# A change to a kernel

A Trainium2 kernel in Tile. Each change is traced through the code before it is run; then its result is given, and at the end why.

## The inputs

From the reference program:

~~~python
D_MODEL = 1024
BATCH = 1
SEQ = 1024
DEPTH = 2
PLE_DIM = 256
N_EVEN = (DEPTH + 1) // 2
N_ODD = DEPTH // 2
A_WIDTH = D_MODEL // 2
A_GROUPS = 4
A_GROUP_DIM = A_WIDTH // A_GROUPS
A_CHUNK = 128
B_HEADS = 4
B_HEAD_DIM = (D_MODEL // 2) // B_HEADS
B_WIDTH = B_HEADS * B_HEAD_DIM
B_CONV = 4
B_CHUNK = 64
C_HEADS = 8
C_HEAD_DIM = D_MODEL // (2 * C_HEADS)
C_VALUE_DIM = 2 * C_HEAD_DIM
Q_BLOCK = 128
D_FF = 4 * D_MODEL
EVEN_IN = 2 * A_WIDTH + 4 * B_WIDTH + 2 * B_HEADS
NORM_EPS = 1e-6
RES_SCALE = 0.5
kernel_name = 'hybrid_gmlp_gdn_diffattn_trunk'
_drawn_inputs = setup_inputs
def setup_inputs(seed: int = 0) -> dict:
    key = jax.random.key(seed)
    ks = jax.random.split(key, 32)
    f32 = jnp.float32
    def normal(k, shape, scale):
        return jax.random.normal(k, shape, f32) * scale
    def gain(k, shape):
        return 1.0 + 0.1 * jax.random.normal(k, shape, f32)
    dt = jnp.exp(jax.random.uniform(ks[9], (N_EVEN, B_HEADS), f32,
                                    minval=math.log(1e-3), maxval=math.log(1e-1)))
    return {
        'x': normal(ks[0], (BATCH, SEQ, D_MODEL), 1.0),
        'p': normal(ks[1], (DEPTH, BATCH, SEQ, PLE_DIM), 1.0),
        'ln_mix_e': gain(ks[2], (N_EVEN, D_MODEL)),
        'w_in_e': normal(ks[3], (N_EVEN, D_MODEL, EVEN_IN), D_MODEL ** -0.5),
        'gmlp_v_gain': gain(ks[4], (N_EVEN, A_WIDTH)),
        'gmlp_ws': normal(ks[5], (N_EVEN, A_GROUPS, A_CHUNK, A_CHUNK), A_CHUNK ** -0.5),
        'gmlp_bs': gain(ks[6], (N_EVEN, A_GROUPS, A_CHUNK)),
        'gdn_conv': normal(ks[7], (N_EVEN, B_CONV, 3 * B_WIDTH), B_CONV ** -0.5),
        'gdn_a_log': jnp.log(jax.random.uniform(ks[8], (N_EVEN, B_HEADS), f32, minval=1.0, maxval=16.0)),
        'gdn_dt_bias': dt + jnp.log(-jnp.expm1(-dt)),
        'gdn_out_gain': gain(ks[10], (N_EVEN, B_HEAD_DIM)),
        'w_out_e': normal(ks[11], (N_EVEN, A_WIDTH + B_WIDTH, D_MODEL), (A_WIDTH + B_WIDTH) ** -0.5 * RES_SCALE),
        'ln_mix_o': gain(ks[12], (N_ODD, D_MODEL)),
        'w_qkv_o': normal(ks[13], (N_ODD, D_MODEL, 3 * C_HEADS * C_VALUE_DIM), D_MODEL ** -0.5),
        'attn_q_gain': gain(ks[14], (N_ODD, C_HEAD_DIM)),
        'attn_k_gain': gain(ks[15], (N_ODD, C_HEAD_DIM)),
        'diff_lambda': normal(ks[16], (N_ODD, 4, C_HEAD_DIM), 0.1),
        'attn_sub_gain': gain(ks[17], (N_ODD, C_VALUE_DIM)),
        'w_out_o': normal(ks[18], (N_ODD, C_HEADS * C_VALUE_DIM, D_MODEL), (C_HEADS * C_VALUE_DIM) ** -0.5 * RES_SCALE),
        'ln_mlp': gain(ks[19], (DEPTH, D_MODEL)),
        'w_mlp1': normal(ks[20], (DEPTH, D_MODEL, D_FF), D_MODEL ** -0.5),
        'w_mlp2': normal(ks[21], (DEPTH, D_FF, D_MODEL), D_FF ** -0.5 * RES_SCALE),
        'ln_ple': gain(ks[22], (DEPTH, D_MODEL)),
        'w_ple_gate': normal(ks[23], (DEPTH, D_MODEL, D_MODEL), D_MODEL ** -0.5),
        'w_ple_proj': normal(ks[24], (DEPTH, PLE_DIM, D_MODEL), PLE_DIM ** -0.5 * RES_SCALE),
    }
def setup_inputs(seed=0):
    import zlib
    import numpy as np
    out = dict(_drawn_inputs(seed))
    spreads = {}
    factors = {'gmlp_v_gain': 3.496,
     'attn_q_gain': 3.067,
     'attn_k_gain': 3.262,
     'ln_ple': 5.002,
     'diff_lambda': 3.143}
    for name, (base, spread) in spreads.items():
        noise = np.random.default_rng([zlib.crc32(name.encode()), seed]).standard_normal(out[name].shape)
        drawn = base * np.exp(spread * noise) if base else spread * noise
        out[name] = __import__('jax').numpy.asarray(drawn.astype(out[name].dtype))
    for name, factor in factors.items():
        out[name] = (out[name] * factor).astype(out[name].dtype)
    return out
~~~

## The kernel

This version passes the check below. Parts that the changes do not touch are left out, as marked.

~~~python
import contextlib
import functools
import itertools
import math
from contextlib import ExitStack
import concourse.bass as bass
import concourse.tile as tile
from concourse import mybir
from concourse.masks import make_identity
F32 = mybir.dt.float32
F32R = mybir.dt.float32r
AF = mybir.ActivationFunctionType
# ... lines 13 to 16 left out
P = 128
D = 1024
S = 1024
KT = D // P
NT = S // P
# ... lines 22 to 41 left out
class Ordered:
# ... lines 43 to 46 left out
    def start(self, lag):
        self.lag, self.last, self.before = lag, None, [None] * lag
        self.floor = None
    def slot(self):
        self.before.append(self.last)
    def behind(self, inst, mark):
        self.tc.add_manual_dep(inst.ins, mark, mybir.DependencyInfo(mybir.DependencyClass.NoSync, mybir.DependencyReason.DATA), reason="order of issue")
    def _next(self, inst):
        self.mark = inst.ins.name
        if self.floor:
            self.behind(inst, self.floor)
# ... lines 58 to 61 left out
        elif self.before[-self.lag] is not None:
            self.behind(inst, self.before[-self.lag].name)
    def matmul(self, *a, **k):
        self._next(self.engine.matmul(*a, **k))
    def transpose(self, *a, **k):
        self._next(self.engine.transpose(*a, **k))
class Weight:
# ... lines 69 to 71 left out
        self.tiles = []
        self.pieces = -(-nk // per)
    def split(self, upto=None):
        while len(self.tiles) < min(upto or self.pieces, self.pieces):
            if len(self.raws) == len(self.tiles):
                self.load()
            self.tiles.append(self.T.parts(self.raws[len(self.tiles)], self.lo_engine))
    def load(self):
        ks = slice(len(self.raws) * self.per, min(self.nk, (len(self.raws) + 1) * self.per))
        raw = self.T.raw(ks.stop - ks.start, self.m)
        for ap, c in self.srcs:
            self.T.nc.sync.dma_start(raw[:, :, c : c + ap.shape[1]], ap.rearrange("(k p) m -> p k m", p=P)[:, ks])
        self.raws.append(raw)
    def at(self, k, cols=slice(None)):
# ... lines 86 to 89 left out
class Trunk:
    def __init__(self, tc, ctx):
# ... lines 92 to 95 left out
        self.hp = ctx.enter_context(tc.tile_pool(name="hs", bufs=1))
        ctx.enter_context(tc.tile_pool(name="gap", bufs=1)).tile([P, 8], F32, name="gap")
        self.tp = ctx.enter_context(tc.tile_pool(name="tmp", bufs=TB))
        self.sp = ctx.enter_context(tc.tile_pool(name="small", bufs=2))
        self.rp = ctx.enter_context(tc.tile_pool(name="region", bufs=1))
        self.ps = ctx.enter_context(tc.tile_pool(name="ps", bufs=2, space=PSUM))
        self.wide = ("mm",)
        self.dp = ctx.enter_context(tc.tile_pool(name="dram", bufs=1, space=DRAM))
# ... lines 104 to 114 left out
        self.hs = [None, None]
    def nm(self, s):
        self.n += 1
        return f"{s}_{self.n}"
# ... lines 119 to 121 left out
    def slot(self, tag, shape, dt=F32, name="s"):
        return self.rp.tile(shape, dt, tag=tag, name=self.nm(name))
    def aux(self, shape, tag, name):
        return self.ps.tile(shape, F32, tag=tag, name=self.nm(name))
# ... lines 126 to 128 left out
    def aux_ps(self):
        return self.aux([P, HT], "aux", "aux")
    def raw(self, n, m):
        return self.wp.tile([P, n, m], F32, tag="raw", name=self.nm("raw"), bufs=RB)
    def parts(self, raw, lo_engine):
        hi, lo = (self.wp.tile(list(raw.shape), F32R, tag="w", name=self.nm("w"), bufs=WB) for _ in range(2))
# ... lines 135 to 161 left out
    def mm3(self, ps, a, b, first, last, more=False):
        mm = functools.partial(self.pe.matmul, skip_group_check=more)
        mm(ps, lhsT=a[0], rhs=b[0], start=first, stop=False)
        mm(ps, lhsT=a[0], rhs=b[1], start=False, stop=False)
        mm(ps, lhsT=a[1], rhs=b[0], start=False, stop=last)
    def new_hs(self):
        self.hs_new = [[None] * KT, [None] * KT]
        self.sqs = [None, None]
# ... lines 170 to 172 left out
    def split(self, src, hi, lo, lo_engine=None):
        inst = self.nc.scalar.copy(hi, src)
        mark = self.casts.pop(0) if self.casts else None
        if mark:
            self.pe.behind(inst, mark)
        inst = (lo_engine or self.nc.vector).tensor_tensor(lo, src, f32(hi), ALU.subtract)
        if self.first_lo:
            self.pe.behind(inst, self.first_lo)
            self.first_lo = None
        self.split_mark = inst.ins.name
        return hi, lo
    def put_h(self, k, half, h, gain):
        nc = self.nc
        hi, lo = self.hs_parts(half, k)
        self.hi_mark = nc.scalar.activation(hi, h, AF.Copy, scale=gain).ins.name
        nc.vector.scalar_tensor_tensor(lo, h, gain, f32(hi), ALU.mult, ALU.subtract)
        self.hs_new[half][k] = (hi, lo)
    def add_square(self, half, h):
        nc = self.nc
        if self.sqs[half] is None:
            self.sqs[half] = self.sp.tile([P, HT], F32, tag=f"sqs{half}", name=self.nm("sqs"), bufs=1)
            nc.scalar.activation(self.sqs[half], h, AF.Square)
        else:
            sq = self.tmp()
            nc.scalar.activation(sq, h, AF.Square)
            nc.vector.tensor_tensor(self.sqs[half], self.sqs[half], sq, ALU.add)
# ... lines 199 to 208 stand in the diff
            nc.vector.tensor_scalar(ms, pt[:, 0:4], 1.0 / D, EPS, ALU.mult, ALU.add)
        r = self.sp.tile([P, 4], F32, tag=f"r{half}", name=self.nm("r"))
        nc.gpsimd.tensor_tensor(r, ms, self.mhalf[:, 0:4], ALU.pow)
        rb = None
        if rows and far:
            d = self.dp.tile([4, P], F32, name=self.nm("rd"))
            nc.sync.dma_start(d.rearrange("t p -> p t"), r)
            rb = self.sp.tile([P, HT], F32, tag=f"rb{half}", name=self.nm("rb"), bufs=1)
            nc.sync.dma_start(rb, d.rearrange("t p -> (t p)").partition_broadcast(P))
        elif rows:
            pb = self.aux_ps()
            for t in range(4):
                self.pe.matmul(pb[:, t * P : (t + 1) * P], lhsT=r[:, t : t + 1].to_broadcast([P, P]), rhs=self.ident, start=True, stop=True)
            rb = self.sp.tile([P, HT], F32, tag=f"rb{half}", name=self.nm("rb"), bufs=1)
            nc.scalar.copy(rb, pb)
        return r, rb
    def mlp(self, x, x_tags, gain, w1, w2, gain_next, h_dram, p, last):
        nc = self.nc
        NCH = 8
        x11, x21, x12, x22 = x[0][0:4], x[0][4:], x[1][0:4], x[1][4:]
        b11, b21 = self.hs_new[0][0:4], self.hs_new[0][4:]
# ... lines 230 to 235 left out
        def operands():
            t3 = []
            for k in range(4):
# ... lines 239 to 241 left out
                t3.append(self.split(x12[k], *self.hs_parts(1, k)))
            t2 = large(("A4", "A5"))
# ... lines 244 to 257 left out
        gd = [[self.dp.tile([2, P, HT], F32, name=self.nm("gd")) for _ in range(NCH)] for _ in range(7)]
# ... lines 259 to 261 left out
        def block(c, r, k):
            out = []
            for i in range(2):
                out.append(self.raw(2, 256))
# ... lines 266 to 268 left out
        def product(raws, b, ps=None):
            a = [self.parts(raw, nc.vector) for raw in raws]
            new = not ps
            ps = ps or [self.mm_ps() for _ in range(2)]
            for i in range(2):
                for k in range(4):
                    self.mm3(ps[i], [y[:, k % 2, i * P : (i + 1) * P] for y in a[k // 2]], b[k], new and k == 0, k == 3, not new)
                marks.append(self.pe.mark)
# ... lines 277 to 313 left out
        def work():
            g12, g21, g22 = (tiles((f"c{8 + 2 * i}", f"c{9 + 2 * i}"), "g") for i in range(3))
            v, g2 = ([self.sp.tile([P, HT], F32, tag=f"{n}{h}", name=self.nm("v"), bufs=1) for n in ("sqs", "rb")] for h in range(2))
# ... lines 317 to 322 left out
        def combine(c, g11, g12, g21, g22, g2):
            for i in range(2):
                tt(g2[i], g11[i], g12[i], ALU.add)
            save(6, c, g2)
            for i in range(2):
                tt(g22[i], g22[i], g2[i], ALU.subtract)
                tt(g21[i], g21[i], g2[i], ALU.subtract)
            save(4, c, g22)
            save(5, c, g21)
# ... lines 332 to 336 left out
        def rest(c):
# ... lines 338 to 360 left out
            combine(c, g11, g12, g21, g22, g2)
# ... lines 362 to 369 left out
        def chained(c):
# ... lines 371 to 394 left out
            combine(c, g11, g12, g21, g22, g2)
        away = {c: self.dp.tile([4, P, HT], F32, name=self.nm("away")) for c in (2, 3, 4)}
        front(0)
        self.pe.floor = marks[0]
        self.rb[1] = self.rms(1, self.sqs_last)[1]
        self.pe.floor = None
# ... lines 401 to 415 left out
        accs = [self.slot(f"A{i}", [P, 4, HT], F32, "acc") for i in range(4)]
# ... lines 417 to 449 left out
        def product2(n, ps, new=False, beside={}):
            for kt in range(NK):
# ... lines 452 to 464 left out
                marks.append(self.pe.mark)
        def add(m0, h, ps, done=lambda m, h: None):
# ... lines 467 to 477 left out
        x, y = ([self.mm_ps() for _ in range(4)] for _ in range(2))
# ... lines 479 to 490 left out
        y = [self.mm_ps() for _ in range(4)]
        rms = {6: lambda: self.take_hs(0, rows=not last, far=True)}
        if last:
            product2(4, y, True)
            add(4, 1, y, put)
            x = [self.mm_ps() for _ in range(4)]
            product2(2, x, True, rms)
            self.mlp_mark = self.pe.mark
            add(0, 1, x, square)
        else:
            product2(2, y, True)
            add(0, 1, y, put)
            product2(4, x, False, rms)
            self.mlp_mark = self.pe.mark
            add(4, 1, x, put)
        self.hs[1] = self.hs_new[1]
        return acc, pT
    def split_p(self, p):
        nc = self.nc
        hi = self.slot("A4", [P, 2, S], F32R, "phi")
        lo = self.slot("A5", [P, 2, S], F32R, "plo")
# ... lines 512 to 524 left out
        raw = self.tmp().rearrange("p (k m) -> p k m", k=2)
# ... lines 526 to 531 left out
    def ple(self, pT, acc, wg, wpj, gain_next, h_dram):
        nc = self.nc
        gates = []
        def close():
            h, m, ps = gates.pop(0)
            pp = self.aux_ps()
# ... lines 538 to 544 left out
            nc.vector.scalar_tensor_tensor(acc[m][h], t2, 0.5, acc[m][h], ALU.mult, ALU.add)
            nc.sync.dma_start(h_dram[m, :, h * HT : (h + 1) * HT], acc[m][h])
            self.add_square(h, acc[m][h])
        hs, rb, sqs = list(self.hs), list(self.rb), self.sqs[1]
        self.new_hs()
        for h in range(2):
            for j in range(4):
                w = self.weight(wg[:, j * 256 : (j + 1) * 256], KT, 256)
                for ml in range(2):
                    m = 2 * j + ml
                    ps = self.mm_ps()
                    for k in range(KT):
                        self.mm3(ps, w.at(k, slice(ml * P, (ml + 1) * P)), hs[h][k], k == 0, k == KT - 1)
                    n = KT * h + m
                    if n == 0:
                        wq = [self.weight_p(wpj, i) for i in range(4)]
                    if n == 2:
                        rb[1] = self.rms(1, sqs, far=True)[1]
                    while len(gates) > (n < 3):
                        close()
                    gates.append((h, m, ps))
# ... lines 566 to 572 stand in the diff
        R = range(4)
        a11, a12, a22 = self.hs[0][0:4], self.hs[0][4:], self.hs[1][4:]
        v_dram = self.dp.tile([NT, P, D], F32, name="v_dram")
        def tt(out, a, b, op):
            nc.vector.tensor_tensor(out, a, b, op)
            return out
        def raw(j, l, k):
            t = self.raw(1, HT)
            c0 = 2 * D + l * HT
            nc.sync.dma_start(t[:, 0], w_qkv[(4 * j + k) * P : (4 * j + k + 1) * P, c0 : c0 + HT])
            return t[:, 0]
        def ring():
            return self.wp.tile([P, 1, HT], F32R, tag="w", name=self.nm("w"), bufs=WB)[:, 0]
        def right(make):
            return [self.split(make(k), ring(), ring()) for k in R]
        def place(tag):
            if tag[0] == "A":
                t = self.slot(tag, [P, 4, HT], F32R, "s")
                return [t[:, k] for k in R]
            return [self.slot(f"c{k}", [P, HT], F32R, "s") for k in R]
        def left(tags, ts):
# ... lines 594 to 598 left out
        def banks():
            return [self.mm_ps() for _ in R]
        def product(ps, a, b, new=False):
# ... lines 602 to 607 left out
        def store(i, l, q, t):
            nc.sync.dma_start(v_dram[4 * i + q, :, l * HT : (l + 1) * HT], t)
        def close(i, l, ps, plus=None):
            for q in R:
                t = self.tmp()
                f = r[i][:, q : q + 1]
                if plus is None:
                    nc.scalar.activation(t, ps[q], AF.Copy, scale=f)
                else:
                    nc.vector.scalar_tensor_tensor(t, ps[q], f, plus[q], ALU.mult, ALU.add)
                store(i, l, q, t)
        b11 = right(lambda k: raw(0, 0, k))
        t1 = [self.slot(f"c{8 + k}", [P, HT], F32, "t1") for k in R]
        t2 = [self.slot(f"c{4 + k}", [P, HT], F32, "t2") for k in R]
        for k in R:
            tt(t1[k], raw(0, 1, k), raw(0, 0, k), ALU.subtract)
        x, y = banks(), banks()
        u = [self.slot(t, [P, HT], F32, "u") for t in ("c12", "c13", "d0")]
        u.append(self.sp.tile([P, HT], F32, tag="rb0", name=self.nm("u"), bufs=1))
        product(x, a11, b11, True)
        copies(u, x, 0)
        b21 = right(lambda k: raw(1, 0, k))
        for k in R:
            tt(t2[k], t1[k], raw(1, 1, k), ALU.subtract)
        product(y, a12, b21, True)
        close(0, 0, y, u)
        for k in R:
            nc.scalar.activation(acc[k][1], acc[k][1], AF.Copy, scale=gain[:, k : k + 1])
            scaled(acc[4 + k][1], 4 + k, 1, acc[k][1], ALU.add)
        s1, s2, s3, s4 = ([acc[m + k][h] for k in R] for m, h in ((4, 1), (0, 0), (0, 1), (4, 0)))
        for k in R:
            scaled(s3[k], k, 0, s3[k], ALU.subtract)
            scaled(s2[k], k, 0, s1[k], ALU.subtract)
        for k in R:
            scaled(s4[k], 4 + k, 0, s2[k], ALU.add)
# ... lines 643 to 648 stand in the diff
        t = [self.slot(f"c{8 + k}", [P, HT], F32, "t") for k in R]
        product(y, s1s, t1s, True)
        copies(t, y, 1)
        def make_t3(k):
            b = raw(1, 1, k)
            return tt(b, b, raw(0, 1, k), ALU.subtract)
        s3s = left(("A4", "A5"), s3)
        t3s = right(make_t3)
        product(x, s3s, t3s)
        close(1, 1, x, t)
        s4s = left(("A3", "A2"), s4)
        b22 = right(lambda k: raw(1, 1, k))
        product(y, s4s, b22)
        close(0, 1, y, u)
        t4s = right(lambda k: tt(t2[k], t2[k], raw(1, 0, k), ALU.add))
        product(x, a22, t4s)
        close(1, 0, x)
        return v_dram
    def ple_out(self, pT, acc, gain, wg, wpj, out):
        nc = self.nc
        o = out.rearrange("(t p) f -> p t f", p=P)
        rh = self.sp.tile([P, NT], F32, tag="rh", name=self.nm("rh"))
        nc.vector.tensor_scalar(rh[:, 0:4], self.r[0], 0.5, None, ALU.mult)
        a11, a12, a22 = self.hs[0][0:4], self.hs[0][4:], self.hs[1][4:]
# ... lines 673 to 683 left out
        def right(n, make):
            b = []
            for k in R:
# ... lines 687 to 689 left out
                else:
                    hi, lo = (self.wp.tile([P, 1, HT], F32R, tag="w", name=self.nm("w"), bufs=WB)[:, 0] for _ in range(2))
                b.append(self.split(src, hi, lo))
# ... lines 693 to 695 left out
        def weight_p(l):
            ws = []
            for k in range(2):
# ... lines 699 to 705 left out
                ws.append(self.split(t[:, 0], hi, lo))
            return ws
        def product(q, a, b, ps=None):
            new = ps is None
# ... lines 710 to 713 left out
        def projected(i, q, wp, cols=slice(0, HT)):
            pp = self.aux_ps()
# ... lines 716 to 725 left out
        def gate(i, q, ps, plus, cols=slice(0, HT)):
            y = self.tmp()
            if plus is not None:
# ... lines 729 to 732 left out
        def put(i, l, q, y, pp, pt, cols=slice(0, HT)):
# ... lines 734 to 743 left out
        u.append(self.sp.tile([P, HT], F32, tag="sqs0", name=self.nm("u"), bufs=1))
        for q in range(3):
            nc.scalar.copy(u[q], pss[q])
        r = self.rms(1, self.sqs[1], rows=False)[0]
        nc.vector.tensor_scalar(rh[:, 4:8], r, 0.5, None, ALU.mult)
        u.append(self.sp.tile([P, HT], F32, tag="sqs1", name=self.nm("u"), bufs=1))
# ... lines 750 to 771 left out
        for q in R:
            ps = product(q, a22, t4s)
            w.append(self.slot(f"c{8 + q}", [P, HT], F32, "w"))
# ... lines 775 to 801 left out
        for q in R:
            pss.append(product(q, s1s, t1s))
# ... lines 804 to 810 left out
        self.pe.floor = self.pe.mark
        pt = transposed(0, 1, 3)
        for y, cols in zip(ys, halves):
            put(0, 1, 3, y, projected(0, 3, wp, cols), pt, cols)
        self.pe.floor = None
    def idle(self, n):
        for _ in range(n):
            self.pe.matmul(self.unread, lhsT=self.ident, rhs=self.ident, start=True, stop=True)
    def load_x(self, rows, half, gain, h_dram, first_gain=None):
# ... lines 820 to 826 left out
        def squares(i, u):
            for t in (2 * u, 2 * u + 1):
                inst = nc.scalar.activation(junk[:, t % 2], rows[t][:, i * HT : (i + 1) * HT], AF.Square, accum_out=ss[:, i, t : t + 1])
# ... lines 830 to 832 left out
        def turn(k, ps, ts):
            for t in ts:
                self.pe.transpose(ps[:, t * P : (t + 1) * P], rows[t][:, k * P : (k + 1) * P], self.ident)
# ... lines 836 to 838 left out
        if not half:
            early = [bank(0), bank(1)]
            for ts, n in ((range(2), WAIT[0]), (range(2, 4), WAIT[1])):
                for k in range(2):
                    turn(k, early[k], ts)
                self.pe.floor = self.pe.mark
                if first_gain:
                    first_gain()
                    self.pe.floor = self.pe.mark
                    first_gain = None
                self.idle(n)
                self.pe.floor = self.pe.mark
        for k in range(KT):
            if early:
                ps = early.pop(0)
            else:
# ... lines 855 to 858 left out
                self.pe.floor = None
            self.put_h(k, half, ps, gain[:, k : k + 1])
            his.append(self.hi_mark)
            if not half and k in (1, 3, 5):
                self.casts.append(self.hi_mark)
            late.append((k, ps))
# ... lines 865 to 869 left out
        with contextlib.nullcontext() if half else self.tc.high_priority(EARLY):
            for i in range(0 if half else 4):
                squares(i // 2, i % 2)
            ms = self.sp.tile([P, 4], F32, tag="ms", name=self.nm("ms"))
            nc.vector.tensor_tensor(ms, ss[:, 0], ss[:, 1], ALU.add)
            nc.vector.tensor_scalar(ms, ms, 1.0 / D, EPS, ALU.mult, ALU.add)
            self.take_hs(half, ms, far=half == 1)
# ... lines 877 to 879 left out
    def attn_consts(self, q_gain, k_gain, lam, sub_gain, lam_init):
# ... lines 881 to 886 left out
        for hd in range(8):
            nc.vector.tensor_scalar(qg[:, hd : hd + 1], qg[:, 7:8], 2.0 ** (hd + 1), None, ALU.mult)
# ... lines 889 to 905 left out
    def attention(self, w_qkv, v_dram, w_out, gain_next, h_dram):
        nc = self.nc
        NB = NT
        hs, r = list(self.hs), list(self.r)
        self.mixed = [[None] * KT, [None] * KT]
        al = self.slot("B", [P, S], F32, "al")
        inst = nc.gpsimd.iota(al, pattern=[[1, S]], base=-(S - P), channel_multiplier=-1, allow_small_or_imprecise_dtypes=True)
        self.pe.behind(inst, self.mlp_mark)
        nc.gpsimd.affine_select(al, al, pattern=[[-1, S]], base=S - P, channel_multiplier=1, compare_op=ALU.is_ge, fill=-1.0e30)
        e2 = self.sp.tile([P, NT], F32, tag="rh", name="e2")
# ... lines 916 to 922 left out
        def proj(label, srcs, t2s, evac):
            def units(w):
                for t2 in t2s:
                    ps = self.mm_ps()
                    for i in range(2):
                        h, c = tok(2 * t2 + i)
                        for k in range(KT):
                            self.mm3(ps[:, 256 * i : 256 * (i + 1)], [x[:, c] for x in hs[h][k]], w.at(k), k == 0, k == KT - 1)
# ... lines 931 to 935 left out
        def proj_qk(hd, qk):
            def evac(t2, ps):
                if not qk:
                    qk.append([self.slot(f"c{2 * (hd % 2) + i}", [P, 4, P], F32, "q") for i in range(2)])
                    qk.append([self.slot(f"c{4 + i}", [P, 4, P], F32, "k") for i in range(2)])
                sq = self.tmp()
                nc.scalar.activation(sq, ps, AF.Square)
                ss = self.sp.tile([P, 2, 4], F32, tag="ss", name=self.nm("ss"))
                nc.vector.tensor_reduce(ss, sq.rearrange("p (t g d) -> p t g d", t=2, g=4), AX.X, ALU.add)
                nc.gpsimd.tensor_tensor(ss, ss, e2[:, 2 * t2 : 2 * t2 + 2].unsqueeze(2).to_broadcast([P, 2, 4]), ALU.add)
                f = self.sp.tile([P, 8], F32, tag="ssf", name=self.nm("ssf"))
                nc.gpsimd.tensor_tensor(f, ss.rearrange("p t g -> p (t g)"), self.mhalf[:, 0:8], ALU.pow)
                def scale():
                    for i in range(2):
                        nc.vector.tensor_tensor(
                            qk[i][t2 // 2][:, 2 * (t2 % 2) : 2 * (t2 % 2) + 2, :].rearrange("p t (g d) -> p t g d", d=64),
                            ps.rearrange("p (t i g d) -> p t i g d", t=2, i=2, d=64)[:, :, i],
                            f.rearrange("p (t i g) -> p t i g", t=2, i=2)[:, :, i].unsqueeze(3).to_broadcast([P, 2, 2, 64]), ALU.mult)
                return scale
            return proj(f"qk{hd}", [w_qkv[:, i * D + hd * P : i * D + (hd + 1) * P] for i in range(2)], range(4), evac)
        half = (slice(0, 64), slice(64, P))
# ... lines 957 to 965 stand in the diff
        def begin(hd):
            qk = qks[hd]
            ks = self.slot(f"A{2 + hd % 2}", [P, 2, S], F32R, "ks")
            def put_k(hf):
                pt = self.aux([P, HT], "tr", "tr")
                for t in range(4):
                    self.pe.transpose(pt[:, t * P : (t + 1) * P], qk[1][hf][:, t, :], self.ident)
                for r in range(2):
                    own, other = half[r], half[1 - r]
                    dst = ks[:, r, hf * HT : (hf + 1) * HT]
                    nc.scalar.activation(dst[own], pt[own], AF.Copy, scale=self.kg[own])
                    nc.vector.scalar_tensor_tensor(dst[other], pt[own], self.kg[own], f32(dst[own]), ALU.mult, ALU.subtract)
            def put_q(b2):
                pt = self.aux([P, HT], "tr", "tr")
                for i in range(2):
                    self.pe.transpose(pt[:, i * P : (i + 1) * P], qk[0][b2 // 2][:, 2 * (b2 % 2) + i, :], self.ident)
                qh = self.slot(f"c{11 + b2 % 2}", [P, 2, 2 * P], F32R, "qh")
                ql = qlow[b2 % 2]
                for r in range(2):
                    own, other = half[r], half[1 - r]
                    g = self.qg[own, hd : hd + 1]
                    nc.scalar.activation(qh[own, r], pt[own, 0 : 2 * P], AF.Copy, scale=g)
                    nc.scalar.activation(qh[other, r], pt[own, 0 : 2 * P], AF.Copy, scale=g)
                    nc.vector.scalar_tensor_tensor(ql[own, r], pt[own, 0 : 2 * P], g, f32(qh[own, r]), ALU.mult, ALU.subtract)
                return qh, ql
            put_k(0)
            heads[hd] = [ks, put_k, put_q, put_q(0)]
        class Block:
# ... lines 994 to 1000 stand in the diff
                        self.sp.tile([P, NB], F32, tag="osq", name=self.nm("osq"))]
                me.sums, me.osq = heads[hd][4:6]
                me.nm = self.sp.tile([P, 2, 2], F32, tag="nm", name=self.nm("nm"))
            def logits(me, r):
                hd, b, n, nm, lg = me.hd, me.b, me.n, me.nm, me.lg[r]
                ks, _, _, (qh, ql) = heads[hd][:4]
                qs = slice((b % 2) * P, (b % 2 + 1) * P)
                nch = (n + HT - 1) // HT
                u0 = (NB - 1 - b) * P
                for c in range(nch):
                    k0, k1 = c * HT, min(n, (c + 1) * HT)
                    ps = self.aux([P, HT], next(qk_tag), "qk")
                    self.pe.matmul(ps[:, : k1 - k0], lhsT=qh[:, r, qs], rhs=ks[:, r, k0:k1], start=True, stop=False)
                    self.pe.matmul(ps[:, : k1 - k0], lhsT=ql[:, r, qs], rhs=ks[:, r, k0:k1], start=False, stop=True)
                    nc.vector.tensor_tensor_reduce(
                        out=lg[:, k0:k1], in0=ps[:, : k1 - k0], in1=al[:, u0 + k0 : u0 + k1], scale=-0.5 ** (hd + 1),
                        scalar=3.0e38 if c == 0 else nm[:, r, 0:1], op0=ALU.add, op1=ALU.min, accum_out=nm[:, r, c : c + 1])
                nc.scalar.activation(lg[:, :n], lg[:, :n], AF.Exp, bias=nm[:, r, nch - 1 : nch], scale=-1.0, accum_out=me.sums[:, b, r : r + 1])
            def combine(me):
                b, n, sums = me.b, me.n, me.sums
                rs = self.sp.tile([P, 1], F32, tag="rs", name=self.nm("rs"))
                nc.vector.reciprocal(rs, sums[:, b, 1:2])
                nc.vector.scalar_tensor_tensor(rs, sums[:, b, 0:1], self.nlam, rs, ALU.mult, ALU.mult)
                nc.vector.scalar_tensor_tensor(me.lg[0][:, :n], me.lg[1][:, :n], rs, me.lg[0][:, :n], ALU.mult, ALU.add)
            def transpose(me):
                me.aT = []
                for c in range((me.n + HT - 1) // HT):
                    k0, k1 = 4 * c, min(me.b + 1, 4 * c + 4)
                    pt = self.aux([P, HT], "tr", "tr")
                    for k in range(k0, k1):
                        self.pe.transpose(pt[:, (k - k0) * P : (k - k0 + 1) * P], me.lg[0][:, k * P : (k + 1) * P], self.ident)
                    me.aT.append(self.slot(next(aT_tag), [P, HT], F32, "aT"))
                    nc.scalar.copy(me.aT[c][:, : (k1 - k0) * P], pt[:, : (k1 - k0) * P])
            def value(me):
# ... lines 1035 to 1044 stand in the diff
                if b % 4 < 3:
                    return
                hf, osq = b // 4, me.osq
                bs = slice(4 * hf, 4 * hf + 4)
                c0 = self.sp.tile([P, 4], F32, tag="c0", name=self.nm("c0"))
                nc.vector.reciprocal(c0, me.sums[:, bs, 0])
                nc.vector.tensor_tensor(osq[:, bs], osq[:, bs], c0, ALU.mult)
                nc.vector.tensor_tensor(osq[:, bs], osq[:, bs], c0, ALU.mult)
                nc.vector.tensor_scalar(osq[:, bs], osq[:, bs], 1.0 / P, EPS, ALU.mult, ALU.add)
                f = self.sp.tile([P, 4], F32, tag="of", name=self.nm("of"))
                nc.gpsimd.tensor_tensor(f, osq[:, bs], self.mhalf[:, 0:4], ALU.pow)
                nc.gpsimd.tensor_tensor(f, f, c0, ALU.mult)
                nc.gpsimd.tensor_tensor(o[hf], o[hf], f.unsqueeze(2).to_broadcast([P, 4, P]), ALU.mult)
                if hd < 7:
                    waiting.append((me.g, hd, hf))
        def put_o(hd, hf, o):
            away = hd < 7
            pt = self.aux([P, HT], "tr", "tr")
            for t in range(4):
                self.pe.transpose(pt[:, t * P : (t + 1) * P], o[:, t, :], self.ident)
            if away:
                u = self.slot(f"c{6 + hf}", [P, HT], F32, "ou")
                hi, lo = [self.tp.tile([P, HT], F32R, tag="t", name=self.nm("o" + n)) for n in ("hi", "lo")]
                nc.scalar.activation(u, pt, AF.Copy, scale=self.sg)
                nc.scalar.copy(hi, u)
                nc.gpsimd.tensor_tensor(lo, u, f32(hi), ALU.subtract)
                nc.sync.dma_start(o_dram[hd, hf, 0], f32(hi))
                nc.sync.dma_start(o_dram[hd, hf, 1], f32(lo))
                return
            hi, lo = parts(hf, hd)
            nc.scalar.activation(hi, pt, AF.Copy, scale=self.sg)
            nc.vector.scalar_tensor_tensor(lo, pt, self.sg, f32(hi), ALU.mult, ALU.subtract)
        def parts(hf, i):
            self.mixed[hf][i] = [self.hp.tile([P, HT], F32R, tag=f"{n}{hf}{i}", name=self.nm("o" + n)) for n in ("hi", "lo")]
            return self.mixed[hf][i]
        def fetch_o(hf, i):
# ... lines 1081 to 1090 stand in the diff
        values(0)
        values(1)
        begin(0)
        marks = [(0, 0), *MARKS]
        state = [0, 0]
        def pump():
            i = state[0] = state[0] + 1
            for (i0, u0), (i1, u1) in zip(marks, marks[1:]):
                if i0 < i <= i1:
                    want = u0 + (u1 - u0) * (i - i0) / (i1 - i0)
                    while state[1] < want:
                        next(fill)
                        state[1] += 1
            if i > TAIL and (state[1] < NQK or i % 4):
                next(tail, None)
        def tails():
            while state[1] < NQK - 8:
                yield
            for i in range(KA[0]):
                fetch_o(0, i)
            while state[1] < NQK:
                yield
            later = iter(range(KA[1]))
            for n, _ in enumerate(self.mix_part(0, KA[0], w_out, h_dram)):
                if n % 4 == 0:
                    for i in itertools.islice(later, 1):
                        fetch_o(1, i)
                yield
            for i in later:
                fetch_o(1, i)
            yield from self.mix_part(1, KA[1], w_out, h_dram)
# ... lines 1122 to 1135 stand in the diff
            if g > 1:
                blocks[g - 2].transpose()
            pump()
            if g < 8 * NB:
# ... lines 1140 to 1145 stand in the diff
            pump()
            if waiting and waiting[0][0] <= g - (4):
                _, i, hf = waiting.pop(0)
                put_o(i, hf, os[i][hf])
            if g < 8 * NB:
                if b % 2 and b < NB - 1:
                    heads[hd][3] = q
                if b == 6 + (hd == 6) and hd < 7:
                    begin(hd + 1)
        for _ in tail:
            pass
        for hf in range(2):
            for i in range(KA[hf], 7):
                fetch_o(hf, i)
        put_o(7, 0, os[7][0])
        put_o(7, 1, os[7][1])
    def mix_part(self, h, n, w_out, h_dram):
        nc = self.nc
        cols = slice(h * HT, (h + 1) * HT)
        res = []
        def load():
            if len(res) < KT:
                res.append(self.slot(f"c{len(res) % (4 if h else 2)}", [P, HT], F32, "res"))
# ... lines 1169 to 1181 left out
    def mix_out(self, h, acc, w_out, h_dram, gain_next, k0=0, late=0):
# ... lines 1183 to 1190 left out
        for m, i in order:
# ... lines 1192 to 1200 left out
            if h == 1 and k0 and (m, i) == (5, 0):
                self.pe.floor = self.rb_mark
            self.mm3(ps, w.at(k, slice(ml * P, (ml + 1) * P)), self.mixed[h][k0 + k], i == 0, i == n - 1)
            self.pe.floor = None
# ... lines 1205 to 1213 left out
        self.sqs_last = self.sqs[h]
        if h == 0:
            self.rb[0] = self.rms(0, self.sqs[0], far=not k0)[1]
            self.rb_mark = self.pe.mark
            def norm(mark=None):
                lows = []
                for m in range(KT):
# ... lines 1221 to 1224 left out
                    elif mark:
                        self.pe.behind(inst, mark)
                    hi, lo = self.hs_new[0][m] = self.hs_parts(0, m)
                    nc.scalar.copy(hi, a)
                    lows.append(nc.vector.tensor_tensor(lo, a, f32(hi), ALU.subtract).ins.name)
# ... lines 1230 to 1237 left out
    def even_mix(self, first, rows_of_rest, rest_of_x, w_in, ws, bs, conv, a_log, dt_bias, v_gain, o_gain, masks, w_out, gain_next, h_dram):
        nc = self.nc
        NC = NT
        G = 4
        HD = 128
# ... lines 1243 to 1257 left out
        hs, r, rb = self.hs, self.r, self.rb
        hs_first = self.hs_new[0]
# ... lines 1260 to 1262 left out
        aux = self.aux
# ... lines 1264 to 1289 left out
        def gates():
# ... lines 1291 to 1302 left out
            for i, ms in enumerate(((U,), (V,), (U, V))):
                for m in ms:
                    self.pe.matmul(pg[:, i], lhsT=m, rhs=flat(g), start=m is ms[0], stop=m is ms[-1])
# ... lines 1306 to 1328 left out
        def proj_qkv(i, j, hfs):
            def units(w):
                for hf in hfs:
                    if (i, hf) not in qkv:
                        qkv[i, hf] = self.slot(f"A{i + 3 * hf}", [P, G, HT], F32, "qkv")
                    first = (i, hf, j) == (1, 0, 0)
                    pss = [self.mm_ps() for _ in range(2)] if first else []
# ... lines 1336 to 1339 left out
                    for ml in range(2):
                        m = i * 4 + j * 2 + ml
                        ps = pss[ml] if first else self.mm_ps()
                        for k in range(0 if first else KT):
                            self.mm3(ps, w.at(k, slice(ml * P, (ml + 1) * P)), hs[hf][k], k == 0, k == KT - 1)
# ... lines 1345 to 1365 left out
        def proj_tok(label, w, t2, done):
            wide = w.m > 256
            ps = [] if wide else [self.mm_ps()]
            for i in range(2):
                t = 2 * t2 + i
                c = slice((t % 4) * P, (t % 4 + 1) * P)
                if wide:
                    ps.append(self.mm_ps())
                o = ps[i][:, 0:264] if wide else ps[0][:, 256 * i : 256 * (i + 1)]
                for k in range(KT):
                    self.mm3(o, [x[:, c] for x in hs[t // 4][k]], w.at(k), k == 0, k == KT - 1)
# ... lines 1377 to 1397 left out
        uv_dram = self.dp.tile([2, NT, P, 512], F32, name="uv_dram")
# ... lines 1399 to 1403 left out
        def proj_uv(col, j):
# ... lines 1405 to 1416 left out
            def with_gates(w):
                yield from beside(units(w), gating, 2, 0 if j else 20)
                if j:
                    for _ in gating:
# ... lines 1421 to 1424 left out
        def norm_v(hf):
            assert len(closed if hf else valued) >= 4
            gv = guv[1, hf] = self.slot(("A2", "A0")[hf], [P, 4, 512], F32, "guv")
# ... lines 1428 to 1451 left out
        def load_u(hf):
            assert len(closed) >= 4
            gu = guv[0, hf] = self.slot(("A1", "A2")[hf], [P, 4, 512], F32, "guv")
            h1 = (256, 512)[hf]
            nc.sync.dma_start(gu[:, :, 0:h1], uv_dram[0, 4 * hf : 4 * hf + 4, :, 0:h1].rearrange("t p f -> p t f"))
        def gate(hf, hs):
            gu, gv = guv[0, hf], guv[1, hf]
            for t in range(4):
                ps = aux([P, G, HD], "aux", "pgm")
                for i in hs:
                    self.pe.matmul(ps[:, i], lhsT=wT[:, i], rhs=gv[:, t, i * HD : (i + 1) * HD], start=True, stop=True)
                for i in hs:
# ... lines 1464 to 1466 left out
            for i in hs:
# ... lines 1468 to 1504 left out
        def blocks(d, u, rows, cols, n=slice(None)):
            return d[u, n, rows, cols].rearrange("n i j -> i n j")
# ... lines 1507 to 1568 left out
        def solve():
# ... lines 1570 to 1574 left out
            for u, p in itertools.product(range(2), range(2)):
                nc.sync.dma_start(ay[p][quad[u][1]], blocks(am_dram, u, slice(64 * p + 32, 64 * p + 64), slice(64 * p, 64 * p + 32)))
            xt = self.slot("A0", [P, 2, 16, 64], F32, "xts")
            nc.gpsimd.memset(xt.rearrange("p a n j -> p (a n j)"), 0.0)
            for u in range(2):
                nc.sync.dma_start(blocks(xt_dram, u, low[1], low[0]), xt[low[u], 0])
            a64 = [self.slot(n, [P, 8, 64], F32, "a64") for n in ("c1", "c6")]
            for i, u in itertools.product(range(2), range(2)):
                nc.sync.dma_start(a64[i][low[u]], blocks(am_dram, u, low[1], low[0], slice(8 * i, 8 * i + 8)))
# ... lines 1584 to 1586 left out
            for j in range(1, 31):
# ... lines 1588 to 1591 left out
                if j % 3 == 1:
                    self.pe.behind(inst, self.pe.mark)
# ... lines 1594 to 1601 left out
        def merge():
# ... lines 1603 to 1606 left out
            def product(*a, **k):
                nonlocal last
                self.pe.floor = last
                self.pe.matmul(*a, start=True, stop=True, **k)
                self.pe.floor = None
            py = [aux([P, 16, 32], "tr", "py") for _ in range(2)]
            for p in (1, 0):
# ... lines 1614 to 1622 left out
                last = self.pe.mark
# ... lines 1624 to 1632 left out
            for p in range(2):
# ... lines 1634 to 1637 left out
                last = self.pe.mark
# ... lines 1639 to 1642 left out
                for u in range(2):
                    nc.sync.dma_start(blocks(xt_dram, u, low[p], low[p]), xt[low[u], p])
# ... lines 1645 to 1651 left out
            last = self.pe.mark
            yield
            z = flat(d).rearrange("p (i n j) -> p i n j", i=2, j=64)
            for i in (1, 0):
# ... lines 1656 to 1658 left out
                last = self.pe.mark
                (nc.vector.tensor_copy if i else nc.scalar.copy)(z[:, i], pz)
                for u in range(2):
                    nc.sync.dma_start(blocks(xt_dram, u, low[0], low[1], slice(8 * i, 8 * i + 8)), z[low[u], i])
# ... lines 1663 to 1695 left out
        def step(c, st):
# ... lines 1697 to 1702 left out
            po = aux([P, G, HD], "sc", "po1")
            for h in range(G):
                self.pe.matmul(po[:, h], lhsT=q[:, h], rhs=st[:, h], start=True, stop=True)
            o = q
            nc.vector.tensor_tensor(o, po, bc(ec[:, c], HD), ALU.mult)
# ... lines 1708 to 1713 left out
            valued.append(c)
            yield
            if c < NC - 1:
# ... lines 1717 to 1722 left out
                states.append(st2)
            po = aux([P, G, HD], "sc", "po2")
            for h in range(G):
                self.pe.matmul(po[:, h], lhsT=qk[:, h], rhs=vn[:, h], start=True, stop=True)
            nc.vector.tensor_tensor(o, o, po, ALU.add)
            outs.append((c, o, vn, rq))
            yield
        def emit_out(c, o, vn, rq):
# ... lines 1731 to 1745 left out
            closed.append(c)
        def mixing():
            t = []
            def acc(m):
                if m % 4 == 0 and len(t) == m // 4:
                    t.append(self.slot(("A1", "A0")[m // 4], [P, 4, HT], F32, "acc"))
# ... lines 1752 to 1755 left out
            for _ in side:
# ... lines 1757 to 1785 left out
        for _ in rest_of_x:
# ... lines 1787 to 1794 left out
        def run(g, slot=True):
# ... lines 1796 to 1806 left out
        def chunk(st, front, n, parts=SLOTS):
            gens = dict(s=st, p=front)
            for what, units in zip(parts, share(n, len(parts))):
                for g in what:
                    run(gens[g], False)
                    self.pe.floor = self.pe.mark
                self.pe.floor = None
# ... lines 1814 to 1818 left out
        ring = self.slot("A0", [P, 4, G, P], F32, "ring")
# ... lines 1820 to 1848 left out
        for _ in fill:
            pass
        for _ in put_b(1):
            pass
def trunk(tc, x, p, ln_mix_e, w_in_e, gmlp_v_gain, gmlp_ws, gmlp_bs, gdn_conv, gdn_a_log, gdn_dt_bias, gdn_out_gain,
          w_out_e, ln_mix_o, w_qkv_o, attn_q_gain, attn_k_gain, diff_lambda, attn_sub_gain, w_out_o, ln_mlp, w_mlp1,
          w_mlp2, ln_ple, w_ple_gate, w_ple_proj, masks, out):
    with ExitStack() as ctx:
        T = Trunk(tc, ctx)
        nc = tc.nc
        h_dram = T.dp.tile([KT, P, S], F32, name="h_dram")
        xs = x[0].rearrange("(h u t p) f -> h u p t f", h=2, u=2, p=P)
        def rows(half, behind_first=None):
            tiles = [T.slot(("A1", "A2", "A4", "A5")[2 * half + u], [P, 2, D], F32, "x") for u in range(2)]
# ... lines 1863 to 1879 left out
        x0 = rows(0, lambda: nc.scalar.dma_start(vr[0:8, 0:P], ln_mix_e[0].rearrange("(k p) -> k p", p=P)))
# ... lines 1881 to 1888 left out
        for _ in T.load_x(x0, 0, gain[0], h_dram, first_gain):
            pass
        x1 = []
        def rows_of_rest():
            x1.extend(rows(1))
# ... lines 1894 to 1900 left out
            pt = T.aux_ps()
# ... lines 1902 to 1906 left out
        for layer in range(2):
            T.wide = ("mm", "tr")
            accs = [None] * 4
            def acc_of(m, h):
                i = 2 * h + m // 4
                if accs[i] is None:
                    accs[i] = T.slot(f"A{i}", [P, 4, HT], F32, "acc")
                return accs[i][:, m % 4]
            if layer:
                T.new_hs()
                for _ in T.mix_out(0, lambda m: acc_of(m, 0), w_out_o[0], h_dram, gain[4], KA[0]):
                    pass
            for _ in T.mix_out(1, lambda m: acc_of(m, 1), (w_out_e, w_out_o)[layer][0], h_dram, gain[3 * layer + 1], KA[1] * layer):
# ... lines 1920 to 1922 left out
            acc, pT = T.mlp(x, (("A0", "A1") if layer else ("A1", "A0"), ("A2", "A3")), gain[3 * layer + 1], w_mlp1[layer], w_mlp2[layer], gain[3 * layer + 2], h_dram, p[layer, 0], layer == 1)
# ... lines 1924 to 1929 left out
            v_dram = T.values(acc, gain[3], w_qkv_o[0])
            T.wide = ("mm",)
            T.attention(w_qkv_o[0], v_dram, w_out_o[0], gain[4], h_dram)
# ... lines 1933 to 1944 left out
def kernel(**inputs):
# ... lines 1946 to 1952 left out
    for name in _INS + ['masks']:
        a = _np.ascontiguousarray(inputs[name]) if name != 'masks' else _masks()
        arrays[f"in_{name}_dram"] = a
        args.append(nc.dram_tensor(f"in_{name}_dram", a.shape, _mybir.dt.from_np(a.dtype), kind="ExternalInput").ap())
    for i, (shape, dtype) in enumerate(_OUTS):
        dt = _mybir.dt.from_np(_np.dtype(dtype))
        args.append(nc.dram_tensor(f"out_{i}_dram", shape, dt, kind="ExternalOutput").ap())
# ... lines 1960 to 1963 left out
~~~

## The check

Each version is built for the chip and then run in the instruction-level simulator with its race detector on. The run must end, and the outputs must be finite and agree with the reference within bounds. A version can fail by a data race, a semaphore race, a deadlock, NaN or inf, wrong values, a read of memory that it has not written, or a refusal by the build. The simulator fills memory that was never written with NaN and refuses most reads of bytes that still belong to an earlier tile. Tile gives a tile its slot at its first write; tiles of one tag take their slots in the order in which the code first writes them, while other ready work may be reordered; a deadlock over slots is found when the kernel is built.

## Change 1, to the kernel above

~~~diff
--- before.py
+++ after.py
@@ -199,10 +199,10 @@
     def take_hs(self, half, ms=None, rows=True, far=False):
         self.r[half], self.rb[half] = self.rms(half, self.sqs[half], ms, rows, far)
         self.hs[half] = self.hs_new[half]
-    def rms(self, half, sqs, ms=None, rows=True, far=False):
+    def rms(self, half, sqs, ms=None, rows=True, far=False, pt=None):
         nc = self.nc
         if ms is None:
-            pt = self.aux_ps()
+            pt = self.aux_ps() if pt is None else pt
             for t in range(4):
                 self.pe.matmul(pt[:, t : t + 1], lhsT=sqs[:, t * P : (t + 1) * P], rhs=self.ones[:, 0:1], start=True, stop=True)
             ms = self.sp.tile([P, 4], F32, tag="ms", name=self.nm("ms"))
@@ -566,7 +566,9 @@
             close()
             for m in range(KT):
                 self.put_h(m, h, acc[m][h], gain_next[:, m : m + 1])
-            self.take_hs(h, rows=False)
+            if h == 0:
+                self.take_hs(0, rows=False)
+        self.hs[1] = self.hs_new[1]
     def values(self, acc, gain, w_qkv):
         nc = self.nc
         r = self.r
@@ -643,6 +645,9 @@
         s2s = left(("A4", "A5"), s2)
         t2s = right(lambda k: t2[k])
         product(x, s2s, t2s)
+        self.pe.floor = self.pe.mark
+        self.r[1] = self.rms(1, self.sqs[1], rows=False, pt=y[0])[0]
+        self.pe.floor = None
         copies(u, x, 0)
         s1s = left(("A0", "c"), s1)
         t1s = right(lambda k: t1[k])
@@ -957,9 +962,8 @@
         qlow = [self.slot(t, [P, 2, 2 * P], F32R, "ql") for t in ("c13", "d0")]
         for t in qlow:
             nc.vector.memset(f32(t), 0.0)
-        lgs = [self.slot(f"A{4 + i}", [P, 2, S], F32, "lg") for i in range(2)]
-        lg0 = [lgs[0][:, 0], lgs[0][:, 1], lgs[1][:, 0]]
-        lg1 = lgs[1][:, 1]
+        lgs = [self.slot(t, [P, 2, S], F32, "lg") for t in ("A4", "A5", "A1")]
+        lg0, lg1 = ([x[:, r] for x in lgs] for r in range(2))
         qk_tag = itertools.cycle(("aux", "sc", "aux"))
         aT_tag = itertools.cycle(("c8", "c9", "c10"))
         heads = {}
@@ -994,7 +998,7 @@
             def __init__(me, hd, b):
                 me.hd, me.b, me.g = hd, b, len(blocks)
                 me.n = (b + 1) * P
-                me.lg = [lg0[len(blocks) % 3], lg1]
+                me.lg = [lg0[len(blocks) % 3], lg1[len(blocks) % 3]]
                 if b == 0:
                     heads[hd] += [
                         self.sp.tile([P, NB, 2], F32, tag="sums", name=self.nm("sums")),
@@ -1035,10 +1039,10 @@
                 hd, b = me.hd, me.b
                 if b % 4 == 0:
                     os[hd].append(self.slot(f"c{6 + b // 4}", [P, 4, P], F32, "o"))
-                o, v = os[hd], vs[hd // 2]
+                o, v = os[hd], vs[:, hd % 2]
                 po = self.aux([P, P], "sc", "po")
                 for k in range(b + 1):
-                    self.pe.matmul(po, lhsT=me.aT[k // 4][:, (k % 4) * P : (k % 4 + 1) * P], rhs=v[:, k, (hd % 2) * P : (hd % 2 + 1) * P], start=k == 0, stop=k == b)
+                    self.pe.matmul(po, lhsT=me.aT[k // 4][:, (k % 4) * P : (k % 4 + 1) * P], rhs=v[:, k], start=k == 0, stop=k == b)
                 nc.vector.tensor_copy(o[b // 4][:, b % 4, :], po)
                 sq = self.tmp(P)
                 nc.scalar.activation(sq, po, AF.Square, accum_out=me.osq[:, b : b + 1])
@@ -1081,10 +1085,10 @@
             for j, t in enumerate(parts(hf, i)):
                 nc.sync.dma_start(f32(t), o_dram[i, hf, j])
         waiting = []
-        qks, vs, os = [[] for _ in range(8)], [], [[] for _ in range(8)]
-        def values(pr):
-            vs.append(self.slot(f"A{pr % 2}", [P, NT, 256], F32, "v"))
-            nc.sync.dma_start(vs[pr], v_dram[:, :, pr * 256 : (pr + 1) * 256].rearrange("t p f -> p t f"))
+        qks, os = [[] for _ in range(8)], [[] for _ in range(8)]
+        vs = self.slot("A0", [P, 2, NT, P], F32, "v")
+        def values(hd):
+            nc.sync.dma_start(vs[:, hd % 2], v_dram[:, :, hd * P : (hd + 1) * P].rearrange("t p f -> p t f"))
         fill = self.stream([proj_qk(hd, qks[hd]) for hd in range(8)])
         for _ in range(16):
             next(fill)
@@ -1122,14 +1126,12 @@
         tail = tails()
         blocks = []
         for g in range(8 * NB + 2):
-            if g in (2 * NB + 2, 4 * NB + 2):
-                values(g // (2 * NB) + 1)
+            if g % NB == 2 and 0 < g // NB < 7:
+                values(g // NB + 1)
             if g < 8 * NB:
                 hd, b = divmod(g, NB)
                 blocks.append(Block(hd, b))
                 blocks[g].logits(0)
-            if 0 < g <= 8 * NB:
-                blocks[g - 1].combine()
             pump()
             if g < 8 * NB and b % 2 and b < NB - 1:
                 q = heads[hd][2]((b + 1) // 2)
@@ -1140,6 +1142,8 @@
                 if b == 3 - (hd < 7):
                     heads[hd][1](1)
                 blocks[g].logits(1)
+            if 0 < g <= 8 * NB:
+                blocks[g - 1].combine()
             pump()
             if g > 1:
                 blocks[g - 2].value()
~~~

### Trace

1. Diff in order.
   - `rms` gains `pt`, an optional PSUM tile in place of `self.aux_ps()`.
   - `ple` calls `take_hs` only for half 0, and half 1 gets `self.hs[1] = self.hs_new[1]`.
   - `values` computes `self.r[1]` after the second `product(x, ...)`, in bank `y[0]`, under a PE floor.
   - `attention`: the logit tiles are now three [P, 2, S] tiles on A4, A5, A1. `lg1` rotates by three.
   - The value tensor is one [P, 2, NT, P] tile on A0, loaded per head.
   - The load trigger becomes `g % NB == 2 and 0 < g // NB < 7`.
   - `combine` of g-1 moves from behind `logits(0)` to behind `logits(1)`.

2. Is `r[1]` read before its new producer? `values` opens with `r = self.r`, the same list object, because `self.r[half] = ...` in `take_hs` assigns elements. The later element assignment is therefore seen through `r`. Printed uses in order: `copies(u, x, 0)`; `close(0, 0, y, u)`, which reads `r[0]`; the new rms comes after `product(x, s2s, t2s)`; then `copies(u, x, 0)`, `copies(t, y, 1)`, `close(1, 1, x, t)`, `close(0, 1, y, u)` and `close(1, 0, x)`. The body of `copies` is left out, but its third argument, read as the half, is 1 only after the rms. `attention` takes `list(self.r)` later still. No printed line reads the old entry.

3. Does `self.sqs[1]` still hold the squares of the new half 1? In `ple`, `new_hs` empties `self.sqs`. The h = 1 closes run `add_square(1, ...)` eight times into tag `sqs1`, bufs=1. The old squares are held in the local `sqs` and consumed at n == 2, before the first half-1 square, as before. Within `values` the small tile taken under a shared tag is `rb0`, not `sqs1`. The printed lines between the two contain no `new_hs`; the lines between `ple` and `values` in `trunk` are left out. The in-place scaling of `acc[k][1]` does not touch the separate `sqs1` tile. It holds finished data.

4. `self.rb[1]`: `take_hs(1, rows=False)` used to set it to None. `values` and `attention` read no rb in the printed text, and layer 1's `mlp` assigns `self.rb[1]` from a fresh rms. A Python reference by itself issues no access.

5. Bank `y[0]`. `product(y, a12, b21, True)` fills it and `close(0, 0, y, u)` reads `ps[q]` for q = 0..3. Then four matmuls write columns 0..3 of `y[0]`, each start=True, stop=True, one column each. Does the second start spoil the first column? The Trainium skill's PSUM page says `first_mm` clears the written-bits over the bank and not the data, and nothing accumulates here, so all four columns survive. The Vector `tensor_scalar` reads `pt[:, 0:4]` into `ms`. Next, `product(y, s1s, t1s, True)` starts a new group and overwrites all 512 columns. The readers and writers name one tile, so the dependencies serialize Vector against PE on the bank: close before rms, the ms read before the product. `x` keeps its open sums in other banks, untouched by the start.

6. Operands of these matmuls: `sqs` slices [128,128] F32, ones [P,1] F32, output F32 in PSUM. The power runs on GpSimd over `ms` and `mhalf`, both SBUF. All are legal, and `y[0]` as an [P, HT] bank contains columns 0..3.

7. Could the floor make a cycle? `self.pe.floor = self.pe.mark` names the last matmul of `product(x, s2s, t2s)`. The rms matmuls need that, `sqs1` and the close of y, all traced earlier. The floor is cleared directly afterwards. The `ms` and `r1` tags rotate through 2 slots, and their earlier tiles have readers wholly in `ple`. Every edge points backward in program order; `copies(u, x, 0)` needs x, `r[0]` and, since it overwrites u, the earlier `close(0, 0, y, u)`.

8. Space on the A tags. An acc-type A tile is 4*512*4 = 8192 bytes. `lgs` entries are 2*1024*4 = 8192. `vs` is 2*8*128*4 = 8192. No slot grows. Owners in attention: A0 vs, A1 lgs[2], A2/A3 ks, A4/A5 lgs[0..1]. A1 previously took the second value tile at the start of attention, so its prior acc contents were already dead there. Later `acc_of(m, 0)` takes A0 and A1 only after `attention`, when the last transpose and value have been traced. `mix_part` takes c tags in the visible part.

9. Value loads, by hand. `values(0)` and `values(1)` fill both halves initially. g=10: 10%8=2, 10//8=1, `values(2)` goes to half 0; head 0's last reader is `blocks[7].value()` at g=9. At g=10 the value of block 8 reads half 1. g=18: `values(3)` goes to half 1; block 15 was valued at g=17, and block 16 reads half 0, loaded at g=10. g=50: 50//8=6, `values(7)` goes to half 1; block 47 (head 5) was valued at g=49. Head 7 is first valued at g=58. g=2 and g=58 are excluded. Heads 2..7 are loaded once each, before use and after the previous owner's last read.

10. Shapes: `v_dram[:, :, hd*P:(hd+1)*P]` rearranged is [P, 8, 128], matching `vs[:, hd % 2]`. The columns equal the old `pr*256 + (hd%2)*128`. `rhs=v[:, k]` is [128,128] for k up to b ≤ 7. Partition stays dim 0 and the last dim is contiguous. The load is a DMA over bytes that PE reads, in one tile, so both the write-after-read and read-after-write are tracked by tile accesses, whether by half or whole.

11. Logit buffers with the moved combine. Iteration g: `logits(0)` of g, transpose g-2, `logits(1)` of g, combine g-1, value g-2. For g=5: buffer 2 is written; its previous owner, block 2, was combined at g=3 and transposed at g=4. Block 4's combine at g=5 reads and writes buffer 1; block 3's transpose reads buffer 0. Block 4 is transposed at g=6. Hence combine no longer has to precede the next `logits(1)`, as a single `lg1` would have required; indexing `lg1[len(blocks) % 3]` satisfies this.

12. Ends: g=0 has no combine. g=64 skips logits, combines block 63 outside the `if g < 8 * NB`, and values 62. g=65 transposes and values block 63. Each block is combined exactly once before its transpose. Every read is `[:, :n]`, all written by the logits chunks, so no NaN fill is met when n grows from 128 to 1024.

13. Small tiles across a head change: at g=8 combine of block 7 uses `me.sums` of head 0 while head 1's sums exist, and the tag has 2 slots. Head 2's sums at g=16 come after block 7's `value` at g=9. `nm` is not read by combine; `rs` is local. PSUM tag sequences are unaltered, because combine takes no bank.

14. Weighing: no fault found. The riskiest access is the rms write into live tile `y[0]`, closed by the earlier `close(0, 0, y, u)` and the following `product(y, s1s, t1s, True)`. Next is `lg1` under the late combine, closed by `lg1[len(blocks) % 3]`. Remaining doubt lies in left-out lines and scheduling over slots. The forecast is that the version passes.

Verdict before the run: it passes the check (chance of passing: 87 in 100).

### Result

The version passed the check.

## Why change 1 passed

A near version deadlocked:

~~~text
DeadlockException: Deadlock detected!
Tile aux_2536_12437 (needed by I-12438, InstMatmult from kernel.py::65) is waiting for a slot of tag 'aux' of pool 'ps' (bufs=2); all of that tag's slots are held by mm_2505_12278, mm_2509_12282.
Tile ql_2623_12928 (needed by I-12930, InstMemset from kernel.py::964) is waiting for a slot of tag 'c13' of pool 'region' (bufs=1); all of that tag's slots are held by u_2513_12286.
Tile ql_2624_12929 (needed by I-12931, InstMemset from kernel.py::964) is waiting for a slot of tag 'd0' of pool 'region' (bufs=1); all of that tag's slots are held by u_2514_12287.
[cut]
~~~

From that version to this one:

~~~diff
--- before.py
+++ after.py
@@ -200,8 +200,8 @@
         self.r[half], self.rb[half] = self.rms(half, self.sqs[half], ms, rows, far)
         self.hs[half] = self.hs_new[half]
-    def rms(self, half, sqs, ms=None, rows=True, far=False):
+    def rms(self, half, sqs, ms=None, rows=True, far=False, pt=None):
         nc = self.nc
         if ms is None:
-            pt = self.aux_ps()
+            pt = self.aux_ps() if pt is None else pt
             for t in range(4):
                 self.pe.matmul(pt[:, t : t + 1], lhsT=sqs[:, t * P : (t + 1) * P], rhs=self.ones[:, 0:1], start=True, stop=True)
@@ -634,7 +634,4 @@
         product(y, a12, b21, True)
         close(0, 0, y, u)
-        self.pe.floor = self.pe.mark
-        self.take_hs(1, rows=False)
-        self.pe.floor = None
         for k in R:
             nc.scalar.activation(acc[k][1], acc[k][1], AF.Copy, scale=gain[:, k : k + 1])
@@ -649,4 +646,7 @@
         t2s = right(lambda k: t2[k])
         product(x, s2s, t2s)
+        self.pe.floor = self.pe.mark
+        self.r[1] = self.rms(1, self.sqs[1], rows=False, pt=y[0])[0]
+        self.pe.floor = None
         copies(u, x, 0)
         s1s = left(("A0", "c"), s1)
~~~

The weakest place is the late `r[1]` inside `values`. By then `x, y = banks(), banks()` holds eight PSUM tiles. Tile pads each of these PSUM tiles to one bank, and the Trainium skill's PSUM page gives eight banks per partition, so no bank is left. `x` stays live until `close(1, 0, x)`.

The near version called `self.take_hs(1, rows=False)`, whose `rms` asks `self.aux_ps()` for a ninth tile. The message shows tag `aux` (bufs=2) held by mm_2505 and mm_2509. Counting back from u_2513 on `c13` and u_2514 on `d0`, the eight banks are 2504 to 2511, so the holders are likely `x[1]` and `y[1]`. Their release needs evacuations that read `r[1]`, such as `close(1, 0, x)`, and `r[1]` needs the ninth tile: a cycle. The waits of both `ql` tiles on the `u` slots likely follow from it.

This version passes `pt=y[0]`, so no further PSUM slot is requested. `y[0]` is free for reuse: `close(0, 0, y, u)` has read it, and `product(y, s1s, t1s, True)` starts afresh over it. The open sums in `x` lie in other banks. The deciding rule, that a slot frees only after its tile's last use, comes from the message and Tile's slot rules.

The lists `lg0` and `lg1`, each rotating by three, keep the moved `combine` correct.

On a chip. No chip run of this version is shown, and a pass in the simulator leaves that open.

The trace in hindsight. The forecast was right. Step 5 decided it: `y[0]` is read by the close, borrowed, then restarted. It showed the borrowing is safe but never counted that `x` and `y` occupy all eight banks, which is why a fresh aux tile cannot be had; step 7 checked floor edges and the `ms` and `r1` slots, not the PSUM slots.

Step 7 is false in "have readers wholly in `ple`": by the printed calls, the `r1` tile two back is made by `self.rms(1, self.sqs_last)` in `mlp`, and its readers are there. The slot is still free.

Steps 2 and 3 rested partly on left-out lines, the body of `copies` and the `trunk` lines between `ple` and `values`. The pass leaves no sign of a stale `r[1]` or `sqs1` in the simulator.

To carry over. When a reduction that needs a PSUM tile moves into code that holds other banks, count the live banks and ask whether their release depends on its result. If it borrows a live tile, check that its last reader precedes the borrowing and that the next product restarts it.
